# A change to a kernel

A Trainium2 kernel in raw Bass. Each change is traced through the code before it is run; then its result is given, and at the end why.

## The inputs

From the reference program:

~~~python
D_MODEL = 1024
BATCH = 1
SEQ = 1024
DEPTH = 1
N_MIXERS = 2
N_HGRN = (DEPTH + N_MIXERS - 1) // N_MIXERS
N_CONV = DEPTH // N_MIXERS
HGRN_EXPAND = 128
HGRN_HEADS = D_MODEL // HGRN_EXPAND
HGRN_DK = HGRN_EXPAND
HGRN_FDIM = HGRN_HEADS * HGRN_DK
HGRN_DV = D_MODEL // HGRN_HEADS
HGRN_CHUNK = 64
CONV_WIDTH = 31
FFN_CONV_WIDTH = 3
D_FF = 2816
N_MOD = 6
EPS = 1e-6
kernel_name = "hybrid_hgrn2_conformer_convffn_adaln"
_drawn_inputs = setup_inputs
def setup_inputs(seed: int = 0) -> dict:
    key = jax.random.key(seed)
    ks = jax.random.split(key, 24)
    D, F = D_MODEL, D_FF
    nrm = lambda k, shape, s: jax.random.normal(k, shape, jnp.float32) * s
    return {
        "x": nrm(ks[0], (BATCH, SEQ, D), 1.0),
        "c": nrm(ks[1], (BATCH, D), 1.0),
        "ada_w": nrm(ks[2], (DEPTH, D, N_MOD * D), 0.5 * D ** -0.5),
        "ada_b": nrm(ks[3], (DEPTH, N_MOD * D), 0.02),
        "pre_mix_g": 1.0 + nrm(ks[4], (DEPTH, D), 0.02),
        "post_mix_g": 1.0 + nrm(ks[5], (DEPTH, D), 0.02),
        "pre_ffn_g": 1.0 + nrm(ks[6], (DEPTH, D), 0.02),
        "post_ffn_g": 1.0 + nrm(ks[7], (DEPTH, D), 0.02),
        "hgrn_w_in": nrm(ks[8], (N_HGRN, D, 2 * HGRN_FDIM + 2 * D), D ** -0.5),
        "hgrn_lb_logits": nrm(ks[9], (DEPTH + 1, HGRN_FDIM), 1.0),
        "hgrn_gnorm_g": 1.0 + nrm(ks[10], (N_HGRN, HGRN_DV), 0.02),
        "hgrn_w_out": nrm(ks[11], (N_HGRN, D, D), D ** -0.5),
        "conv_w_in": nrm(ks[12], (N_CONV, D, 2 * D), D ** -0.5),
        "conv_b_in": nrm(ks[13], (N_CONV, 2 * D), 0.02),
        "conv_dw_w": nrm(ks[14], (N_CONV, CONV_WIDTH, D), CONV_WIDTH ** -0.5),
        "conv_dw_b": nrm(ks[15], (N_CONV, D), 0.02),
        "conv_ln_g": 1.0 + nrm(ks[16], (N_CONV, D), 0.02),
        "conv_ln_b": nrm(ks[17], (N_CONV, D), 0.02),
        "conv_w_out": nrm(ks[18], (N_CONV, D, D), D ** -0.5),
        "conv_b_out": nrm(ks[19], (N_CONV, D), 0.02),
        "ffn_w_up": nrm(ks[20], (DEPTH, D, 2 * F), D ** -0.5),
        "ffn_dw_w": nrm(ks[21], (DEPTH, FFN_CONV_WIDTH, 2 * F), FFN_CONV_WIDTH ** -0.5),
        "ffn_dw_b": nrm(ks[22], (DEPTH, 2 * F), 0.02),
        "ffn_w_down": nrm(ks[23], (DEPTH, F, D), F ** -0.5),
    }
def setup_inputs(seed=0):
    import zlib
    import numpy as np
    out = dict(_drawn_inputs(seed))
    spreads = {}
    factors = {'pre_mix_g': 7.453,
     'post_mix_g': 8.0,
     'pre_ffn_g': 20.739,
     'post_ffn_g': 34.09,
     'hgrn_gnorm_g': 8.0,
     'ffn_dw_b': 21.505}
    for name, (base, spread) in spreads.items():
        noise = np.random.default_rng([zlib.crc32(name.encode()), seed]).standard_normal(out[name].shape)
        drawn = base * np.exp(spread * noise) if base else spread * noise
        out[name] = __import__('jax').numpy.asarray(drawn.astype(out[name].dtype))
    for name, factor in factors.items():
        out[name] = (out[name] * factor).astype(out[name].dtype)
    return out
~~~

## The kernel

This version passes the check below. Parts that the changes do not touch are left out, as marked.

~~~python
from contextlib import ExitStack
import concourse.bass as bass
from concourse import mybir
ALU = mybir.AluOpType
ACT = mybir.ActivationFunctionType
F32 = mybir.dt.float32
F32R = mybir.dt.float32r
I32 = mybir.dt.int32
AX_X = mybir.AxisListType.X
P = 128
EPS = 1e-6
BANK = 512
class Tally:
    def __init__(self):
        self.base, self.n = 0, 0
    def up(self):
        self.n += 1
        return 1
    @property
    def now(self):
        return self.base + self.n
    def restart(self, base):
        self.base, self.n = base, 0
def hybrid_layer(nc, x, c, ada_w, ada_b, pre_mix_g, post_mix_g, pre_ffn_g, post_ffn_g,
                 w_in, lb_logits, gnorm_g, w_out, w_up, dw_w, dw_b, w_down, out):
    T, D = x.shape[1], x.shape[2]
    NT = T // P
    KD = D // P
    H = KD
    F = w_down.shape[1]
    FT = F // P
    TH = T // BANK
    LEVELS = 7
    MASKED = 5
    AC = BANK
    JH = KD // 2
    START_PIECES = 2 * D // AC
    PIECES = 6 * D // AC - START_PIECES
    CP = AC // P
# ... lines 40 to 47 left out
    Q_COL, F_COL, I_COL, G_COL = 0, D, 2 * D, 3 * D
    x1_rows = nc.dram_tensor("x_after_mixer", (NT, P, D), F32, kind="Internal").ap()
    ctx = ExitStack()
    with ctx:
        def sb(name, shape, dt=F32, where=None):
            return (where or ctx).enter_context(nc.sbuf_tensor(name, shape, dt))
        def sem(name):
            return ctx.enter_context(nc.semaphore(name))
        ident = sb("ident", [P, P])
        ones = sb("ones", [P, P])
        level_mask = sb("level_mask", [P, MASKED, P // 2])
        minus_half = sb("minus_half", [P, 8])
        VR = 7 * KD + 1
# ... lines 61 to 101 left out
        START_PE = 2
        START_COLS = [v * D + r * AC for r in range(2) for v in range(2)]
        start_acc = [ada_acc[:, :], states[:, 0:AC // P, :].rearrange("p n d -> p (n d)")]
        start_row = mod_flat[0:1, 0:AC]
        x_sb = oT
        vec_rows = tok[0:VR, 0, :]
        dw_rows = states[0:2 * FT, 0:4, :]
        h_f32 = [q_dec[:, 0:BANK], q_dec[:, BANK:T],
                 tok[:, 0:NT // 2, :].rearrange("p n d -> p (n d)"), tok[:, NT // 2:NT, :].rearrange("p n d -> p (n d)")]
        head.close()
        project = ExitStack()
        slabs = sb("slabs", [P, 3, D], F32, project)
        WO_EARLY = 5
# ... lines 115 to 118 left out
        def wo_split(k, part):
            return wo_early[:, k, part, :] if k < WO_EARLY else wo_late[:, k - WO_EARLY, part, :]
# ... lines 121 to 125 left out
        raw.close()
        wd_split0 = sb("wd_split0", [P, 2, BANK], F32R, up)
        wd_raw01 = sb("wd_raw01", [P, 2, BANK], F32, up)
        up_split = sb("up_split", [P, 2, 2, KD, P], F32R, up)
        act = sb("act", [P, FT, T], F32, up)
# ... lines 131 to 135 left out
        a_split1 = sb("a_split1", [P, 2, T], F32R, down)
        wd_split1 = sb("wd_split1", [P, 2, BANK], F32R, down)
        a_split2 = sb("a_split2", [P, 2, T], F32R, down)
        wd_split2 = sb("wd_split2", [P, 2, BANK], F32R, down)
        wd_raw23 = sb("wd_raw23", [P, 2, BANK], F32, down)
        y_gained = sb("y_gained", [P, NT, D], F32, down)
        down.close()
# ... lines 143 to 146 left out
        POOL_TILES = (1, 4)
        squares = act[:, NT:NT + NT // 2, :].rearrange("p n (two d) -> p (n two) d", two=2)
        ps = ctx.enter_context(nc.psum_tensor("ps", [P, 8, BANK], F32))
        def pair(n):
            return ps[:, 2 * n:2 * n + 2, :].rearrange("p a b -> p (a b)")
        UNITS = [(r * (KD // 2) + n, half) for r in range(2) for half in range(2) for n in range(KD // 2)]
        UNIT_BANK = [4, 5, 6, 2, 3] + [4 + u % 3 for u in range(NT + KD - 5)]
        UNIT_BEFORE = [max([v for v in range(u) if UNIT_BANK[v] == UNIT_BANK[u]], default=None)
                       for u in range(NT + KD)]
        TAKES = LEVELS + 2
        def masks(n):
            return 2 * n if n <= 2 else n + 2
# ... lines 159 to 181 left out
        c_sig = sem("c_sig")
        x_squared = sem("x_squared")
        x_mean = sem("x_mean")
        x_normed = sem("x_normed")
# ... lines 186 to 259 left out
        def _(sp):
# ... lines 261 to 270 left out
            def load_w(n, col):
                sp.dma_start(w_raw[:, n % 2, :, :], w_in_cols[:, :, col]).then_inc(w_in_arrived[n % 2], 16)
            def load_piece(p):
                for s in range(2):
                    if not isinstance(p, int) or p > 0:
                        sp.wait_ge(ada_used, 2 * p - 1 + s)
                    sp.dma_start(ada_raw[:, s, :, :], ada_cols[:, s * JH:(s + 1) * JH,
                                                               bass.ts(p + START_PIECES, AC)]).then_inc(ada_in[s], 16)
                    if s == 1:
                        if not isinstance(p, int) or p > 0:
                            sp.wait_ge(ada_summed, p)
                        sp.dma_start(ada_bias[:, :], ada_b[:, bass.ts(p + START_PIECES, AC)]).then_inc(ada_in[1], 16)
            for i in range(NT):
                sp.dma_start(x_sb[:, i, :], x_rows[i]).then_inc(x_in[i], 16)
            for m in range(2 * START_PIECES):
                before = m - len(ada_slot)
# ... lines 287 to 341 left out
            for kk in range(4):
                if kk == 0:
                    sp.wait_ge(up_lo[1], FT)
                if kk == 2:
                    sp.wait_ge(upped[1], FT)
                sp.dma_start(wd_raw[kk], w_down_rows[kk, :, 0:BANK]).then_inc(wd_in[kk], 16)
            with sp.Fori(1, FT // 4) as m:
                for s in range(4):
                    sp.wait_ge(wd_lo, 4 * m + s - 3)
                    sp.dma_start(wd_raw[s], w_down_rows[4 * m + s, :, 0:BANK]).then_inc(wd_in[s], 16)
            for s in range(2):
                sp.wait_ge(wd_lo, FT + s - 5)
                sp.dma_start(wd_raw[s], w_down_rows[FT - 2 + s, :, 0:BANK]).then_inc(wd_in[s], 16)
            for s in range(2):
                sp.wait_ge(wd_lo, FT + s - 3)
                sp.dma_start(wd_raw[2 + s], w_down_rows[s, :, BANK:D]).then_inc(wd_in[2 + s], 16)
            def load_right(m, s):
                sp.wait_ge(wd_lo, FT + 4 * m + s - 1)
                sp.dma_start(wd_raw[s], w_down_rows[4 * m + s + 2, :, BANK:D]).then_inc(wd_in[s], 16)
            with sp.Fori(0, FT // 4 - 2) as m:
                for s in range(4):
# ... lines 363 to 379 left out
        def _(pool):
            own = Tally()
            pool.memset(ident[:, :], 0.0).then_inc(pool_own, own.up())
            pool.memset(level_mask[:, :, :], 1.0).then_inc(pool_own, own.up())
            pool.memset(ones[:, :], 1.0).then_inc(consts_made, 1)
            pool.memset(minus_half[:, :], -0.5).then_inc(consts_made, 1)
            pool.wait_ge(pool_own, own.now)
# ... lines 387 to 426 left out
        def _(sa):
            for i in range(NT):
                sa.wait_ge(x_in[i], 16)
                if i > 0:
                    sa.wait_ge(x_squared, i)
                sa.activation(pair(0), x_sb[:, i, :], ACT.Square,
                              accum_out=tiny[:, 5, i:i + 1]).then_inc(x_squared, 1)
                if i == 1:
                    sa.wait_ge(lb_shifted, 1)
                    sa.activation(stat[:, 5:7, :], stat[:, 5:7, :], ACT.Exp).then_inc(lb_exp, 1)
                    sa.activation(cond[:, :], vec_cols[:, 0:KD], ACT.Sigmoid).then_inc(c_sig, 1)
            def split_w(n, s, load):
                sa.wait_ge(w_in_arrived[s], 16 * load)
                if not isinstance(n, int) or n >= 2:
                    sa.wait_ge(projected, n - 1)
                sa.activation(w_split[:, s, 0, :, :], w_raw[:, s, :, :], ACT.Copy).then_inc(w_hi, 1)
            def ada_row(p, dst):
                sa.wait_ge(ada_spread, p + 1)
                sa.activation(mod_flat[:, bass.ts(dst, AC)], ps[:, 6, :], ACT.Copy).then_inc(ada_rowed, 1)
            def copy_start(p):
                sa.wait_ge(start_rowed, p + 1)
                sa.activation(start_row, ps[0:1, 7, :], ACT.Copy).then_inc(start_copied, 1)
            copy_start(0)
            split_w(0, 0, 1)
            copy_start(1)
            for u, (k, half) in enumerate(UNITS):
# ... lines 453 to 455 left out
                if u >= 4:
                    sa.wait_ge(h_split, u - 3)
                for dst in (h_f32[u % 4], hT[:, 0, k, 0:BANK])[:2 - half]:
                    last = sa.activation(dst, ps[:, UNIT_BANK[u], :], ACT.Identity, bias=mix_shift[:, k:k + 1],
                                         scale=mix_scale[:, k:k + 1])
                last.then_inc(h_scaled, 1)
# ... lines 462 to 466 left out
            def sigmoid_f(h):
                sa.wait_ge(projected, 4 * h + 1)
                if not isinstance(h, int) or h > 0:
                    sa.wait_ge(sig_used, 3 * h)
                sa.activation(gate[:, :], pair(0), ACT.Sigmoid).then_inc(sig_done, 1)
            def head_front(h):
                sa.wait_ge(projected, 4 * h + 2)
                sa.wait_ge(sig_used, 3 * h + 1)
                sa.activation(gate[:, :], pair(1), ACT.Sigmoid).then_inc(sig_done, 1)
                split_w(4 * h + 3, 1, 2 * h + 2)
                sa.wait_ge(projected, 4 * h + 3)
                sa.wait_ge(sig_used, 3 * h + 2)
                sa.activation(gate[:, :], pair(0), ACT.Copy).then_inc(values_copied, 1)
            def head_values(h):
                sa.wait_ge(values_turned, h + 1)
                sa.activation(v_tok[:, :, :].rearrange("p n d -> p (n d)"), pair(3), ACT.Copy).then_inc(v_ready, 1)
            def sigmoid_g(h):
                sa.wait_ge(projected, 4 * h + 4)
                sa.activation(gate[:, :], pair(1), ACT.Sigmoid).then_inc(sig_done, 1)
            def head_keys(h):
                sa.wait_ge(keys_turned, h + 1)
                sa.activation(tok[:, :, :].rearrange("p n d -> p (n d)"), pair(3), ACT.Copy).then_inc(keys_ready, 1)
            def head_square(h):
                sa.wait_ge(o_ready, h + 1)
                sa.activation(tok[:, :, :].rearrange("p n d -> p (n d)"), pair(3), ACT.Square).then_inc(o_squared, 1)
# ... lines 492 to 504 left out
            def split_wo(k):
                sa.wait_ge(wo_in[k % 2], 16 * (k // 2 + 1))
                sa.activation(wo_split(k, 0), slabs[:, 1 + k % 2, :], ACT.Copy).then_inc(wo_hi, 1)
            def split_o(i, q):
                if not isinstance(i, int) or i > 0:
                    sa.wait_ge(o_used[q], i)
                sa.activation(o_split[:, q, 0, :, :],
                              oT[:, q * (KD // 2):(q + 1) * (KD // 2), bass.ts(i, P)],
                              ACT.Copy).then_inc(o_hi[q], 1)
# ... lines 514 to 527 left out
            def square_y(i, u):
                sa.wait_ge(o_used[1], i + 1)
                sa.activation(pair(3), pair(u), ACT.Square, accum_out=tiny[:, 6, 0:1]).then_inc(y_squared, 1)
            def scale_h2(i, ks=range(KD)):
                sa.wait_ge(x1_turned, i + 1)
                for k in ks:
                    done = sa.activation(norm_tile[:, k * P:(k + 1) * P], pair(2)[:, k * P:(k + 1) * P],
                                         ACT.Identity, bias=ffn_shift[:, k:k + 1], scale=ffn_scale[:, k:k + 1])
                done.then_inc(h2_scaled, 1)
            def norm_x1(i, u):
                sa.wait_ge(x1_made, i + 1)
                sa.activation(pair(3), mod_rows[:, 1 + u, :], ACT.Square,
                              accum_out=tiny[:, 7, 0:1]).then_inc(x1_squared, 1)
                if not isinstance(i, int) or i > 0:
                    sa.wait_ge(h2_split, i)
                sa.wait_ge(rooted, 2 + H + 2 * i + 2)
                sa.activation(norm_tile, mod_rows[:, 1 + u, :], ACT.Copy,
                              scale=stat[:, 3, 0:1]).then_inc(x1_normed, 1)
# ... lines 546 to 556 left out
            def mixer_tile(i, u):
                split_o(i + 1, 0)
                square_y(i, u)
                split_o(i + 1, 1)
                scale_h2(i - 1)
                norm_x1(i, u)
# ... lines 563 to 567 left out
            def split_up(j, s):
                sa.wait_ge(up_in[s], 16 * (j + 1))
                if not isinstance(j, int) or j > 0:
                    sa.wait_ge(upped[s], j)
                sa.activation(up_split[:, s, 0, :, :], up_raw[:, s, :, :], ACT.Copy).then_inc(up_hi[s], 1)
# ... lines 573 to 580 left out
            def first_tap(j, s, dst):
                ft = j + s * FT
                sa.wait_ge(upped[s], j + 1)
                if not isinstance(j, int) or j > 0:
                    sa.wait_ge(gated, j)
                sa.activation(dst, pair(s), ACT.Identity, bias=dw_cols[:, 3, bass.ds(ft, 1)],
                              scale=dw_cols[:, 2, bass.ds(ft, 1)]).then_inc(tap0[s], 1)
            def sigmoid_a(j):
                sa.wait_ge(conved[0], j + 1)
                sa.activation(sig_a, conv_a, ACT.Sigmoid).then_inc(a_sig, 1)
# ... lines 591 to 605 left out
            def split_down(kk, k, r, load, freed=lambda kk: kk - 1, s=None):
                s = r % 2 if s is None else s
                if freed:
                    sa.wait_ge(downed, freed(kk))
                sa.activation(a_split[s][:, 0, :], act[:, k, :], ACT.Copy).then_inc(a_hi, 1)
                sa.wait_ge(wd_in[r], 16 * load)
                sa.activation(wd_split[s][:, 0, :], wd_raw[r], ACT.Copy).then_inc(wd_hi, 1)
            def square_out(half, t):
                sa.wait_ge(y_bank, half * NT + t + 1)
                sa.activation(y_gained[:, t, 0:BANK] if half == 0 else squares[:, t, :], ps[:, t, :], ACT.Square,
                              accum_out=tiny[:, half, t:t + 1]).then_inc(out_squared, 1)
            sa.wait_ge(up_lo[1], FT)
# ... lines 618 to 647 left out
        def _(ve):
            own = Tally()
            def link(ins):
                ins.then_inc(dve_own, own.up())
                ve.wait_ge(dve_own, own.now)
            ve.wait_ge(vecs_turned, 1)
            ve.tensor_copy(vec_cols[:, :], ps[:, 4, 0:VR]).then_inc(vecs_copied, 1)
            ve.wait_ge(vecs_copied, 1)
            l0, l1 = vec_cols[:, 3 * KD:4 * KD], vec_cols[:, 4 * KD:5 * KD]
# ... lines 657 to 660 left out
            ve.wait_ge(dw_turned, 1)
            ve.tensor_copy(dw_cols[:, :, :].rearrange("p t n -> p (t n)"), ps[:, 5, 0:8 * FT]).then_inc(vecs_copied, 1)
            ve.wait_ge(lb_exp, 1)
            link(ve.tensor_tensor(stat[:, 7, :], e0, e1, ALU.add))
# ... lines 665 to 670 left out
            for r in range(2):
                some = slice(r * (NT // 2), (r + 1) * (NT // 2))
                ve.wait_ge(x_squared, (r + 1) * (NT // 2))
                ve.tensor_scalar(tiny[:, 0, some], tiny[:, 5, some], 1.0 / D, EPS,
                                 ALU.mult, ALU.add).then_inc(x_mean, 1)
                ve.wait_ge(rooted, r + 1)
                for i in range(r * (NT // 2), (r + 1) * (NT // 2)):
                    ve.tensor_scalar(x_sb[:, i, :], x_sb[:, i, :], stat[:, 0, i:i + 1], None,
                                     ALU.mult).then_inc(x_normed, 1)
            def split_w(n, s):
                ve.wait_ge(w_hi, n + 1)
                ve.tensor_tensor(w_split[:, s, 1, :, :], w_raw[:, s, :, :], w_split[:, s, 0, :, :].bitcast(F32),
                                 ALU.subtract).then_inc(w_lo, 1)
# ... lines 684 to 702 left out
            def start_piece(p):
                acc = start_acc[p % 2]
                ve.wait_ge(start_in[2 * p], 16)
                if p >= 2:
                    ve.wait_ge(start_rowed, p - 1)
                for j in range(KD - START_PE):
                    m = 2 * p + j // JH
                    if j == JH:
                        ve.wait_ge(start_in[m], 16)
                    src = ada_slot[m % len(ada_slot)][:, j % JH, :]
                    if j == 0:
                        ins = ve.tensor_scalar(acc, src, cond[:, j:j + 1], None, ALU.mult)
                    else:
                        ins = ve.scalar_tensor_tensor(out=acc, in0=src, scalar=cond[:, j:j + 1],
                                                      in1=acc, op0=ALU.mult, op1=ALU.add)
                    if j < KD - START_PE - 1:
                        link(ins)
                ins.then_inc(start_summed, 1)
            def start_mod(p):
                some = slice(p // 2 * CP, (p // 2 + 1) * CP)
                first = 5 * KD + p % 2 * KD + p // 2 * CP
                bias = vec_cols[:, first:first + CP]
                ve.wait_ge(start_turned, p + 1)
                if p % 2 == 0:
                    ve.tensor_tensor(mix_shift[:, some], ps[:, 7, 0:CP], bias, ALU.add).then_inc(mix_made, 1)
                else:
                    link(ve.scalar_tensor_tensor(out=mix_scale[:, some], in0=ps[:, 7, 0:CP], scalar=1.0, in1=bias,
                                                 op0=ALU.add, op1=ALU.add))
                    ve.tensor_tensor(mix_scale[:, some], mix_scale[:, some],
                                     vec_cols[:, KD:2 * KD][:, some], ALU.mult).then_inc(mix_made, 1)
            def modulation(shift, scale, gain):
                ve.tensor_copy(shift[:, :], ps[:, 1, 0:KD])
                return ve.scalar_tensor_tensor(out=scale[:, :], in0=ps[:, 1, KD:2 * KD], scalar=1.0, in1=gain,
                                               op0=ALU.add, op1=ALU.mult)
            def split_units(first, end):
                for u in range(first, end):
                    k, half = UNITS[u]
                    hi, lo = (hT[:, part, k, half * BANK:(half + 1) * BANK] for part in range(2))
                    ve.wait_ge(h_scaled, u + 1)
                    if half == 1:
                        link(ve.tensor_copy(hi, h_f32[u % 4]))
                    ve.tensor_tensor(lo, h_f32[u % 4], hi.bitcast(F32), ALU.subtract).then_inc(h_split, 1)
# ... lines 745 to 757 left out
            def forget(h):
                ve.wait_ge(sig_done, 3 * h + 1)
                ve.tensor_scalar(f_dec[:, :], gate[:, :], high[:, bass.ds(h, 1)], low[:, bass.ds(h, 1)],
                                 ALU.mult, ALU.add).then_inc(sig_used, 1)
            def chunks(ap):
                return ap[:, :].rearrange("p (c t) -> p c t", t=P)
            def halves(n):
                return pair(n + 1).rearrange("p (c g t) -> p c g t", g=2, t=P // 2)
            def mask_diagonal(n):
                some = slice(n - 1, P, 2)
                ve.copy_predicated(chunks(scores)[:, :, some],
                                   ident[:, some].bitcast(I32).unsqueeze(1).broadcast_to((P, NT, P // 2)),
                                   halves(n)[:, :, 0, :]).then_inc(masked, 1)
            def mask(n, bank_n):
                half = 1 << (n - 1)
                if n > MASKED:
                    for b in range(P // (2 * half)):
                        left = 2 * b * half
                        last = ve.tensor_copy(
                            chunks(scores)[left:left + half, :, left + half:left + 2 * half],
                            ps[left:left + half, bank_n, :].rearrange(
                                "p (c t) -> p c t", t=P // 2)[:, :, b * half:(b + 1) * half])
                    last.then_inc(masked, 1)
                    return
                ve.copy_predicated(
                    scores[:, :].rearrange("p (n two w) -> p n two w", two=2, w=half)[:, :, 1, :],
                    level_mask[:, n - 1, :].bitcast(I32).unsqueeze(1).broadcast_to((P, NT, P // 2)),
                    ps[:, bank_n, :].rearrange("p (n w) -> p n w", w=half) if n > 2 else
                    halves(n)[:, :, 1, :]).then_inc(masked, 1)
            TOTAL_AT = [None, 0] + [T - (T >> (j - 1)) for j in range(2, LEVELS + 1)]
            def total(j):
                n = T >> j
                return f_dec[:, :] if j == 0 else totals[:, TOTAL_AT[j]:TOTAL_AT[j] + n]
            def next_total(j):
                tj = total(j).rearrange("p (n two) -> p n two", two=2)
                ve.tensor_tensor(total(j + 1).unsqueeze(2), tj[:, :, 0:1], tj[:, :, 1:2], ALU.mult)
# ... lines 794 to 818 left out
            def head_start(h):
                ve.wait_ge(sig_used, 3 * h + 1)
                ve.tensor_scalar(k_dec[:, :], f_dec[:, :], -1.0, 1.0, ALU.mult, ALU.add)
                ve.wait_ge(sig_done, 3 * h + 2)
                ve.tensor_tensor(q_act[:, :], pair(1), gate[:, :], ALU.mult).then_inc(sig_used, 1)
                ve.wait_ge(sig_used, 3 * h + 2)
                ve.tensor_tensor(q_dec[:, :], q_act[:, :], f_dec[:, :], ALU.mult).then_inc(decayed, 1)
                split_w(4 * h + 3, 1)
                for n in (1, 2):
                    take_level(h, n)
            def gate_out(h):
                ve.wait_ge(sig_done, 3 * h + 3)
                ve.tensor_tensor(g_act[:, :], pair(1), gate[:, :], ALU.mult).then_inc(sig_used, 1)
            def head_states(h):
                tot = total(LEVELS)
                kv = pair(2).rearrange("p (c d) -> p c d", d=P)
                ve.wait_ge(chunk_kv, h + 1)
                link(ve.tensor_copy(states[:, 0, :], kv[:, 0, :]))
                for ch in range(1, NT - 1):
                    ins = ve.scalar_tensor_tensor(out=states[:, ch, :], in0=states[:, ch - 1, :],
                                                  scalar=tot[:, ch:ch + 1], in1=kv[:, ch, :],
                                                  op0=ALU.mult, op1=ALU.add)
                    if ch < NT - 2:
                        link(ins)
                ins.then_inc(states_ready, 1)
            def head_norm(h, meanwhile=()):
                o = pair(3).rearrange("p (c d) -> p c d", d=P)
                ve.wait_ge(o_squared, h + 1)
                link(ve.reduce_sum(tiny[:, 2, :], tok[:, :, :], axis=AX_X))
                ve.tensor_scalar(tiny[:, 1, :], tiny[:, 2, :], 1.0 / P, EPS, ALU.mult, ALU.add).then_inc(o_mean, 1)
                for step in meanwhile:
                    step()
                ve.wait_ge(rooted, h + 3)
                ve.tensor_tensor(tok[:, :, :], o, stat[:, 1, :].unsqueeze(2).broadcast_to((P, NT, P)),
                                 ALU.mult).then_inc(o_normed, 1)
            def head_end(h):
                ve.wait_ge(o_turned, h + 1)
                ve.wait_ge(sig_used, 3 * h + 3)
                ve.scalar_tensor_tensor(out=oT[:, h, :], in0=pair(2), scalar=vec_cols[:, 7 * KD:VR],
                                        in1=g_act[:, :], op0=ALU.mult, op1=ALU.mult).then_inc(head_out, 1)
# ... lines 859 to 879 left out
            def split_wo(k):
                ve.wait_ge(wo_hi, k + 1)
                ve.tensor_tensor(wo_split(k, 1), slabs[:, 1 + k % 2, :], wo_split(k, 0).bitcast(F32),
                                 ALU.subtract).then_inc(wo_lo, 1)
            def split_o(i, q):
                ve.wait_ge(o_hi[q], i + 1)
                ve.tensor_tensor(o_split[:, q, 1, :, :],
                                 oT[:, q * (KD // 2):(q + 1) * (KD // 2), bass.ts(i, P)],
                                 o_split[:, q, 0, :, :].bitcast(F32), ALU.subtract).then_inc(o_lo[q], 1)
# ... lines 889 to 918 left out
            def make_x1(i, u, times):
                x1 = mod_rows[:, 1 + u, :]
                ve.wait_ge(y_squared, i + 1)
                ve.tensor_scalar(tiny[:, 2, 0:1], tiny[:, 6, 0:1], 1.0 / D, EPS,
                                 ALU.mult, ALU.add).then_inc(y_mean, 1)
                if not isinstance(times, int) or times > 0:
                    ve.wait_ge(x1_stored[u], 16 * times)
                ve.wait_ge(rooted, 2 + H + 2 * i + 1)
                link(ve.scalar_tensor_tensor(out=x1, in0=pair(u), scalar=stat[:, 2, 0:1], in1=mod_rows[:, 0, :],
                                             op0=ALU.mult, op1=ALU.mult))
                ve.wait_ge(xt_in[u], 16 * (times + 1))
                ve.tensor_tensor(x1, x1, slabs[:, 1 + u, :], ALU.add).then_inc(x1_made, 1)
            def mean_x1(i):
                ve.wait_ge(x1_squared, i + 1)
                ve.tensor_scalar(tiny[:, 3, 0:1], tiny[:, 7, 0:1], 1.0 / D, EPS,
                                 ALU.mult, ALU.add).then_inc(x1_mean, 1)
            def split_h2(i, ks=slice(0, KD), scaled=1):
                h2 = norm_tile.rearrange("p (k t) -> p k t", t=P)[:, ks]
                hi, lo = hT[:, 0, ks, bass.ts(i, P)], hT[:, 1, ks, bass.ts(i, P)]
                ve.wait_ge(h2_scaled, i + scaled)
                link(ve.tensor_copy(hi, h2))
                ve.tensor_tensor(lo, h2, hi.bitcast(F32), ALU.subtract).then_inc(h2_split, 1)
# ... lines 941 to 943 left out
            def mixer_tile(i, u, times):
                split_o(i + 1, 0)
                make_x1(i, u, times)
                split_o(i + 1, 1)
                split_h2(i - 1)
                mean_x1(i)
# ... lines 950 to 958 left out
            def split_up(j, s):
                ve.wait_ge(up_hi[s], j + 1)
                ve.tensor_tensor(up_split[:, s, 1, :, :], up_raw[:, s, :, :],
                                 up_split[:, s, 0, :, :].bitcast(F32), ALU.subtract).then_inc(up_lo[s], 1)
# ... lines 963 to 969 left out
            def more_taps(j, s, dst):
                ft = j + s * FT
                ve.wait_ge(tap0[s], j + 1)
                link(ve.scalar_tensor_tensor(out=dst[:, 1:T], in0=pair(s)[:, 0:T - 1],
                                             scalar=dw_cols[:, 1, bass.ds(ft, 1)], in1=dst[:, 1:T],
                                             op0=ALU.mult, op1=ALU.add))
                ve.scalar_tensor_tensor(out=dst[:, 2:T], in0=pair(s)[:, 0:T - 2],
                                        scalar=dw_cols[:, 0, bass.ds(ft, 1)], in1=dst[:, 2:T],
                                        op0=ALU.mult, op1=ALU.add).then_inc(conved[s], 1)
            def gate_ffn(j):
                ve.wait_ge(conved[1], j + 1)
                link(ve.tensor_tensor(conv_b, conv_b, conv_a, ALU.mult))
                ve.wait_ge(a_sig, j + 1)
                ve.tensor_tensor(act[:, j, :], conv_b, sig_a, ALU.mult).then_inc(gated, 1)
            base, per = own.now, 3
            with ve.Fori(0, FT - 1) as j:
                own.restart(base + j * per)
                more_taps(j, 0, conv_a)
                split_up(j + 1, 0)
                more_taps(j, 1, conv_b)
                split_up(j + 1, 1)
                gate_ffn(j)
                assert own.n == per
            own.restart(base + (FT - 1) * per)
            more_taps(FT - 1, 0, conv_a)
            def split_down(kk, k, r, s=None):
                s = r % 2 if s is None else s
                ve.wait_ge(a_hi, kk + 1)
                ve.tensor_tensor(a_split[s][:, 1, :], act[:, k, :], a_split[s][:, 0, :].bitcast(F32),
                                 ALU.subtract).then_inc(a_lo, 1)
                ve.wait_ge(wd_hi, kk + 1)
                ve.tensor_tensor(wd_split[s][:, 1, :], wd_raw[r], wd_split[s][:, 0, :].bitcast(F32),
                                 ALU.subtract).then_inc(wd_lo, 1)
            split_down(0, 0, 0)
            more_taps(FT - 1, 1, conv_b)
            split_down(1, 1, 1)
            gate_ffn(FT - 1)
            split_down(2, 2, 2)
            split_down(3, 3, 3)
            with ve.Fori(1, FT // 4) as m:
                for r in range(4):
                    split_down(4 * m + r, 4 * m + r, r)
            split_down(FT - 2, FT - 2, 0)
            split_down(FT - 1, FT - 1, 1)
            split_down(FT, 0, 2)
            g2 = mod_rows[:, 3, :]
            for t in range(NT):
                ve.wait_ge(out_squared, t + 1)
                ve.tensor_tensor(y_gained[:, t, 0:BANK], ps[:, t, :], g2[:, 0:BANK], ALU.mult).then_inc(left_kept, 1)
            split_down(FT + 1, 1, 3)
            ve.tensor_scalar(tiny[:, 5, :], tiny[:, 0, :], 1.0 / D, EPS, ALU.mult, ALU.add).then_inc(left_mean, 1)
            with ve.Fori(0, FT // 4 - 1) as m:
                for r in range(4):
                    split_down(FT + 2 + 4 * m + r, 4 * m + r + 2, r)
            for r in range(3):
                split_down(2 * FT - 4 + r, FT - 4 + r, r)
            split_down(2 * FT - 1, FT - 1, 3, 2)
            def finish(t):
                ve.wait_ge(right_kept, t + 1)
                ve.wait_ge(out_rooted, t + 1)
                ve.wait_ge(x1_back[t], 16)
                ve.scalar_tensor_tensor(out=out_sb[:, t, :], in0=y_gained[:, t, :], scalar=stat[:, 4, t:t + 1],
                                        in1=out_sb[:, t, :], op0=ALU.mult, op1=ALU.add).then_inc(out_made, 1)
            ve.wait_ge(left_mean, 1)
            for t in range(NT):
                ve.wait_ge(out_squared, NT + t + 1)
                ve.tensor_tensor(y_gained[:, t, BANK:D], ps[:, t, :], g2[:, BANK:D], ALU.mult).then_inc(right_kept, 1)
                ve.scalar_tensor_tensor(out=tiny[:, 4, t:t + 1], in0=tiny[:, 1, t:t + 1], scalar=1.0 / D,
                                        in1=tiny[:, 5, t:t + 1], op0=ALU.mult, op1=ALU.add).then_inc(out_mean, 1)
                if t > 0 and t - 1 not in POOL_TILES:
                    finish(t - 1)
            finish(NT - 1)
        @block.tensor
        def _(pe):
            HI, LO = 0, 1
            PARTS = ((HI, HI), (HI, LO), (LO, HI))
            def turn(dst, src, n=P):
                return pe.transpose(dst, src, ident[0:n, 0:n])
            pe.wait_ge(consts_made, 3 + MASKED + 1)
            pe.wait_ge(vec_in, 16 * 6)
            turn(ps[:, 4, 0:VR], vec_rows, VR).then_inc(vecs_turned, 1)
            pe.wait_ge(dw_in, 32)
            for t in range(4):
                last = turn(ps[:, 5, 2 * FT * t:2 * FT * (t + 1)], dw_rows[:, t, :], 2 * FT)
            last.then_inc(dw_turned, 1)
            def spread(p):
                pe.wait_ge(ada_summed, p + 1)
                pe.matmul(ps[:, 6, :], ones[:, :], ada_acc[:, :], start=True, stop=True).then_inc(ada_spread, 1)
            def turn_mods(row):
                for v in range(2):
                    for k in range(KD):
                        last = turn(ps[:, 1, v * KD + k:v * KD + k + 1],
                                    mod_rows[0:1, row + v, k * P:(k + 1) * P], 1)
                last.then_inc(mod_turned, 1)
            def project_tile(s, half, k):
                for n, (a, b) in enumerate(PARTS):
                    last = pe.matmul(ps[:, 2 * s + half, :], w_split[:, s, a, k, :],
                                     hT[:, b, k, half * BANK:(half + 1) * BANK],
                                     start=(k == 0 and n == 0), stop=(k == KD - 1 and n == 2))
                return last
            def project_quarter(s, half, kh, done=None):
                for k in range(kh * (KD // 2), (kh + 1) * (KD // 2)):
                    last = project_tile(s, half, k)
                if done is not None:
                    last.then_inc(done, 1)
            def group(s, quarter, n, freed=None, count=None):
                if quarter == 0:
                    pe.wait_ge(w_lo, n + 1)
                    if freed is not None:
                        pe.wait_ge(freed, count)
                project_quarter(s, quarter // 2, quarter % 2, projected if quarter == 3 else None)
            def chunk(ap, ch):
                return ap[:, ch * P:(ch + 1) * P]
            def level(h, n, bank_n, masked_n=None):
                half = 1 << (n - 1)
                pe.wait_ge(decayed, 8 * h + n)
                if masked_n is not None:
                    pe.wait_ge(masked, TAKES * h + masks(masked_n))
                for ch in range(NT):
                    if n <= 2:
                        fours = q_rows[:, :, n - 1 + ch * P:n - 1 + (ch + 1) * P].rearrange(
                            "p g (n w) -> p g n w", w=2 * n)
                        last = pe.matmul(chunk(pair(n + 1), ch), chunk(k_dec, ch), fours[:, :, :, 0:n],
                                         start=True, stop=True)
                        continue
                    if n <= MASKED:
                        moving = chunk(q_dec, ch).rearrange("p (n two w) -> p n two w", two=2, w=half)[:, :, 1, :]
                        last = pe.matmul(ps[:, bank_n, ch * (P // 2):(ch + 1) * (P // 2)], chunk(k_dec, ch), moving,
                                         start=True, stop=True)
                        continue
                    for b in range(P // (2 * half)):
                        left, at = 2 * b * half, ch * (P // 2) + b * half
                        last = pe.matmul(ps[left:left + half, bank_n, at:at + half],
                                         chunk(k_dec, ch)[:, left:left + half],
                                         chunk(q_dec, ch)[:, left + half:left + 2 * half], start=True, stop=True)
                last.then_inc(scored, 1)
            def turn_values(h):
                pe.wait_ge(values_copied, h + 1)
                pe.wait_ge(masked, TAKES * h + masks(2))
                for ch in range(NT):
                    last = turn(chunk(pair(3), ch), chunk(gate, ch))
                last.then_inc(values_turned, 1)
            def turn_keys(h):
                pe.wait_ge(decayed, 8 * h + 8)
                pe.wait_ge(v_ready, h + 1)
                for ch in range(NT):
                    last = turn(chunk(pair(3), ch), chunk(k_dec, ch))
                last.then_inc(keys_turned, 1)
            def keys_values(h):
                pe.wait_ge(keys_ready, h + 1)
                pe.wait_ge(masked, TAKES * h + TAKES)
                for ch in range(NT - 1):
                    last = pe.matmul(chunk(pair(2), ch), tok[:, ch, :], v_tok[:, ch, :], start=True, stop=True)
                last.then_inc(chunk_kv, 1)
            def outputs(h):
                pe.wait_ge(ada_rowed, h + 1)
                pe.wait_ge(states_ready, h + 1)
                for ch in range(NT):
                    last = pe.matmul(chunk(pair(3), ch), chunk(scores, ch), v_tok[:, ch, :],
                                     start=True, stop=(ch == 0))
                    if ch > 0:
                        last = pe.matmul(chunk(pair(3), ch), chunk(q_dec, ch), states[:, ch - 1, :],
                                         start=False, stop=True)
                last.then_inc(o_ready, 1)
            def turn_outputs(h):
                pe.wait_ge(o_normed, h + 1)
                for ch in range(NT):
                    last = turn(chunk(pair(2), ch), tok[:, ch, :])
                last.then_inc(o_turned, 1)
            def turn_unit(u):
                k, half = UNITS[u]
                pe.wait_ge(x_normed, (half + 1) * (NT // 2))
                if UNIT_BEFORE[u] is not None:
                    pe.wait_ge(h_scaled, UNIT_BEFORE[u] + 1)
                for n in range(NT // 2):
                    last = turn(ps[:, UNIT_BANK[u], n * P:(n + 1) * P],
                                x_sb[:, half * (NT // 2) + n, k * P:(k + 1) * P])
                last.then_inc(x_turned, 1)
            def start_piece(p):
                m = 2 * p + 1
                row = ps[0:1, 7, :]
                pe.wait_ge(start_in[m], 16)
                if p > 0:
                    pe.wait_ge(mix_made, p)
                for k in range(KD - START_PE, KD):
                    pe.matmul(row, cond[:, k:k + 1], ada_slot[m % len(ada_slot)][:, k - JH, :],
                              start=(k == KD - START_PE), stop=False)
                pe.wait_ge(start_summed, p + 1)
                pe.matmul(row, ones[:, 0:1], start_acc[p % 2], start=False, stop=True).then_inc(start_rowed, 1)
            def turn_start(p):
                pe.wait_ge(start_copied, p + 1)
                for tile in range(CP):
                    last = turn(ps[:, 7, tile:tile + 1], start_row[:, tile * P:(tile + 1) * P], 1)
                last.then_inc(start_turned, 1)
            def start_products(s, half, ks):
                pe.wait_ge(w_lo, s + 1)
                for k in ks:
                    if s == 0:
                        pe.wait_ge(h_split, UNITS.index((k, half)) + 1)
                    last = project_tile(s, half, k)
                if (half, k) == (1, KD - 1):
                    last.then_inc(projected, 1)
            first, second = range(KD // 2), range(KD // 2, KD)
            pe.wait_ge(vecs_copied, 2)
            for u in range(4):
                turn_unit(u)
            pe.matmul(ps[:, 7, :], ones[:, :], x_sb[:, 0, 0:BANK], start=True, stop=True)
            turn_unit(4)
            pe.wait_ge(cond_made, 1)
            start_piece(0)
            turn_start(0)
            start_piece(1)
            turn_start(1)
            for u in (5, 6, 7):
                turn_unit(u)
            start_piece(2)
            start_products(0, 0, first)
            turn_start(2)
            for u in (8, 9, 10):
                turn_unit(u)
            start_products(1, 0, first)
            start_piece(3)
            start_products(0, 1, first[:1])
            turn_start(3)
            start_products(0, 1, first[1:])
            turn_unit(11)
            start_products(1, 1, first[:2])
            turn_unit(12)
            start_products(1, 1, first[2:])
            turn_unit(13)
            start_products(0, 0, second[:1])
            turn_unit(14)
            start_products(0, 0, second[1:2])
            turn_unit(15)
            start_products(0, 0, second[2:])
            start_products(0, 1, second)
            start_products(1, 0, second)
            start_products(1, 1, second)
            def head_first_half(h):
                for quarter in range(4):
                    group(0, quarter, 4 * h + 2, sig_done, 3 * h + 1)
                    if quarter == 1:
                        level(h, 1, None)
                    if quarter == 2:
                        level(h, 2, None)
                    if quarter == 3:
                        level(h, 3, 4, 1)
                for quarter in range(4):
                    group(1, quarter, 4 * h + 3, sig_used, 3 * h + 2)
                    if quarter == 0:
                        turn_values(h)
                        level(h, 4, 5)
                    if quarter == 1:
                        level(h, 5, 4, 3)
                    if quarter == 2:
                        level(h, 6, 5, 4)
                    if quarter == 3:
                        level(h, 7, 4, 5)
            with pe.Fori(0, H - 1) as h:
                head_first_half(h)
                for quarter in range(4):
                    group(0, quarter, 4 * h + 4, values_copied, h + 1)
                    if quarter == 0:
                        turn_keys(h)
                    if quarter == 1:
                        keys_values(h)
                    if quarter == 2:
                        spread(h)
                    if quarter == 3:
                        outputs(h)
                for quarter in range(4):
                    group(1, quarter, 4 * h + 5, sig_used, 3 * h + 3)
                    if quarter == 2:
                        turn_outputs(h)
            def mix_out(i, u, q, kqs=range(KD // 2), first=False):
                pe.wait_ge(o_lo[q], i + 1)
                for kq in kqs:
                    k = q * (KD // 2) + kq
                    if first:
                        pe.wait_ge(wo_lo, k + 1)
                    for half in range(2):
                        for n, (a, b) in enumerate(PARTS):
                            last = pe.matmul(ps[:, 2 * u + half, :], o_split[:, q, a, kq, :],
                                             wo_split(k, b)[:, half * BANK:(half + 1) * BANK],
                                             start=(k == 0 and n == 0), stop=(k == KD - 1 and n == 2))
                if kqs[-1] == KD // 2 - 1:
                    last.then_inc(o_used[q], 1)
            last_head = H - 1
            head_first_half(last_head)
            pe.wait_ge(v_ready, H)
            spread(PIECES - 1)
            pe.wait_ge(ada_rowed, PIECES)
            turn_keys(last_head)
            turn_mods(1)
            keys_values(last_head)
            pe.wait_ge(mods_made, 2)
            mix_out(0, 0, 0, range(0, 2), True)
            outputs(last_head)
            mix_out(0, 0, 0, range(2, 4), True)
            pe.wait_ge(sig_used, 3 * H)
            mix_out(1, 1, 0, range(0, 1))
            turn_outputs(last_head)
            mix_out(1, 1, 0, range(1, 3))
            mix_out(0, 0, 1, first=True)
            mix_out(1, 1, 0, range(3, 4))
            mix_out(1, 1, 1)
            def turn_x1(i):
                pe.wait_ge(x1_normed, i + 1)
                for k in range(KD):
                    last = turn(chunk(pair(2), k), chunk(norm_tile, k))
                last.then_inc(x1_turned, 1)
            turn_x1(0)
            with pe.Fori(0, NT // 2 - 1) as ii:
                for u in range(2):
                    i = 2 * ii + 2 + u
                    pe.wait_ge(x1_made, 2 * ii + u + 1)
                    for q in range(2):
                        mix_out(i, u, q)
                    turn_x1(i - 1)
            def up_half(s, half, done=None, ks=range(KD)):
                for k in ks:
                    for n, (a, b) in enumerate(PARTS):
                        last = pe.matmul(ps[:, 2 * s + half, :], up_split[:, s, a, k, :],
                                         hT[:, b, k, half * BANK:(half + 1) * BANK],
                                         start=(k == 0 and n == 0), stop=(k == KD - 1 and n == 2))
                if done is not None:
                    last.then_inc(done, 1)
            pe.wait_ge(x1_made, NT - 1)
            pe.wait_ge(up_lo[0], 1)
            pe.wait_ge(h2_split, NT // 2)
            up_half(0, 0)
            pe.wait_ge(x1_made, NT)
            pe.wait_ge(up_lo[1], 1)
            up_half(1, 0, ks=range(0, KD // 2))
            turn_x1(NT - 1)
            up_half(1, 0, ks=range(KD // 2, KD))
            pe.wait_ge(h2_split, NT)
            up_half(0, 1, ks=range(0, KD // 2))
            pe.wait_ge(h2_split, NT + 1)
            up_half(0, 1, upped[0], range(KD // 2, KD))
            up_half(1, 1, upped[1])
            with pe.Fori(1, FT) as j:
                for s in range(2):
                    pe.wait_ge(up_lo[s], j + 1)
                    pe.wait_ge(conved[s], j)
                    up_half(s, 0)
                    up_half(s, 1, upped[s])
            def down_tile(s, t, start, stop):
                for n, (a, b) in enumerate(PARTS):
                    last = pe.matmul(ps[:, t, :], a_split[s][:, a, t * P:(t + 1) * P], wd_split[s][:, b, :],
                                     start=(start and n == 0), stop=(stop and n == 2))
                return last
            def down_step(kk, s):
                pe.wait_ge(wd_lo, kk + 1)
                for t in range(NT):
                    last = down_tile(s, t, False, False)
                last.then_inc(downed, 1)
            def down_half(half):
                base = half * FT
                pe.wait_ge(wd_lo, base + 1)
                for t in (4, 5, 6, 7, 0, 1, 2, 3) if half == 0 else range(NT):
                    if half == 1:
                        pe.wait_ge(left_kept, t + 1)
                    elif t in (0, 2):
                        pe.wait_ge(conved[t // 2], FT)
                    last = down_tile(0, t, True, False)
                last.then_inc(downed, 1)
                down_step(base + 1, 1)
                with pe.Fori(1, FT // 2 - 2) as kk:
                    for s in range(2):
                        down_step(base + 2 * kk + s, s)
                down_step(base + FT - 4, 0)
                if half == 0:
                    down_step(base + FT - 3, 1)
                    down_step(base + FT - 2, 0)
                    pe.wait_ge(wd_lo, base + FT)
                    for t in range(NT):
                        down_tile(1, t, False, True).then_inc(y_bank, 1)
                    return
                ready = {1: FT - 2, 0: FT - 1, 2: FT}
                for s, t in ([(1, t) for t in range(5)] + [(0, t) for t in range(3)] + [(2, t) for t in range(3)] +
                             [(0, 3), (2, 3), (0, 4), (2, 4)] + [(s, t) for t in range(5, NT) for s in (1, 0, 2)]):
                    if s in ready:
                        pe.wait_ge(wd_lo, base + ready.pop(s))
                    last = down_tile(s, t, False, s == 2)
                    if s == 2:
                        last.then_inc(y_bank, 1)
            down_half(0)
            down_half(1)
_INS = ["x", "c", "ada_w", "ada_b", "pre_mix_g", "post_mix_g", "pre_ffn_g", "post_ffn_g", "hgrn_w_in",
        "hgrn_lb_logits", "hgrn_gnorm_g", "hgrn_w_out", "ffn_w_up", "ffn_dw_w", "ffn_dw_b", "ffn_w_down"]
def kernel(**inputs):
    import numpy as _np
    import concourse.bacc as _bacc
    from concourse import mybir as _mybir
    from concourse.bass_utils import run_bass_kernel_spmd as _run
    nc = _bacc.Bacc("TRN2", target_bir_lowering=False, num_devices=1)
    arrays, args = {}, []
    for name in _INS:
        a = _np.ascontiguousarray(inputs[name])
        arrays[f"in_{name}"] = a
        args.append(nc.dram_tensor(f"in_{name}", a.shape, _mybir.dt.from_np(a.dtype), kind="ExternalInput").ap())
    shape = arrays["in_x"].shape
    args.append(nc.dram_tensor("out_x", shape, _mybir.dt.from_np(_np.dtype("float32")), kind="ExternalOutput").ap())
    hybrid_layer(nc, *args)
    r = _run(nc, [arrays], core_ids=[0])
    return r.results[0]["out_x"]
~~~

## The check

Each version is built for the chip and then run in the instruction-level simulator with its race detector on. The run must end, and the outputs must be finite and agree with the reference within bounds. A version can fail by a data race, a semaphore race, a deadlock, NaN or inf, wrong values, a read of memory that it has not written, or a refusal by the build. The simulator fills memory that was never written with NaN and refuses most reads of bytes that still belong to an earlier tile.

## Change 1, to the kernel above

~~~diff
--- before.py
+++ after.py
@@ -1169,17 +1169,24 @@
                     last = project_tile(s, half, k)
                 if (half, k) == (1, KD - 1):
                     last.then_inc(projected, 1)
+            def keep_warm(n):
+                for _ in range(n):
+                    pe.matmul(ps[:, 1, :], ones[:, :], x_sb[:, 0, 0:BANK], start=True, stop=True)
             first, second = range(KD // 2), range(KD // 2, KD)
             pe.wait_ge(vecs_copied, 2)
             for u in range(4):
                 turn_unit(u)
-            pe.matmul(ps[:, 7, :], ones[:, :], x_sb[:, 0, 0:BANK], start=True, stop=True)
+            pe.wait_ge(x_squared, NT)
+            keep_warm(1)
             turn_unit(4)
             pe.wait_ge(cond_made, 1)
             start_piece(0)
             turn_start(0)
+            keep_warm(3)
             start_piece(1)
+            keep_warm(1)
             turn_start(1)
+            keep_warm(3)
             for u in (5, 6, 7):
                 turn_unit(u)
             start_piece(2)
~~~

### Trace

1. The diff, in order.
 - Hunk a defines `keep_warm(n)`: n matmuls into `ps[:, 1, :]` (bank 1, 128 partitions), stationary `ones`, moving `x_sb[:, 0, 0:BANK]`.
 - Hunk b removes one matmul of the same operands into bank 7.
 - Hunk c adds `pe.wait_ge(x_squared, NT)` and `keep_warm(1)` before `turn_unit(4)`.
 - Hunk d adds `keep_warm(3)` after `turn_start(0)`, `keep_warm(1)` after `start_piece(1)`, and `keep_warm(3)` after `turn_start(1)`.

2. Legality and names. `ones` is [128, 128] F32 and `x_sb[:, 0, 0:512]` is [128, 512] F32. The output is 512 fp32, exactly one bank, as the Trainium skill requires in its PSUM rules. All names are visible in the tensor block: `x_squared` comes from `sem("x_squared")`, and `x_sb` is used by `turn_unit`.

3. Does the new wait end? NT = 1024/128 = 8. ScalarE issues `.then_inc(x_squared, 1)` for i = 0..7, so the total is exactly 8. At i == 1 it waits `lb_shifted`, which VectorE gives after `vecs_turned`; PE did that turn earlier. `dw_turned` is earlier too. No printed line makes a Square depend on PE work after unit 3. UNITS gives u = 0..3 as half 0 and u = 4..7 as half 1, so `turn_unit(4)` already needs `x_normed` 8. VectorE reaches that only after `ve.wait_ge(x_squared, 8)`. The new wait asks for nothing that the next instruction did not already need, so no cycle appears.

4. Could the count be met by other increments? Each Square with i > 0 waits `x_squared` i, so the increments are chained: trip 1 after 1, trip 4 after 4, trip 7 after 7. Value 8 means that all eight have completed.

5. Bank 1 against ScalarE. `sa.activation(pair(0), x_sb[:, i, :], ACT.Square...)` writes banks 0 and 1. Without a wait, the first warm matmul could collide with Squares 4..7. The wait for 8 orders it after the last one. ScalarE next touches `pair(0)` in `sigmoid_f`, behind `projected` 1, which PE raises after every warm matmul. MATMULs start and complete in program order, so that read is ordered.

6. Bank 1 against VectorE. Printed start work uses bank 4 (`vecs_turned`), bank 5 (`dw_turned`), and bank 7 (`start_mod`). `modulation` reads bank 1 after the later `turn_mods`. GpSimd cannot access PSUM. ScalarE's unit evacuations use banks 4, 5, 6, 2, 3 and then 4..6; none is bank 1.

7. Is a live result in bank 1 lost? Its first real group is `start_products(0, 1, first[:1])`, issued after `start_piece(3)`, hence after all eight warm matmuls (1+3+1+3). At k = 0, n = 0 it has `start=True`, which clears the bits and overwrites. The last warm matmul is before unit 5, so no projection group is open then.

8. Does anything depend on the removed bank 7 write? `start_piece(0)` writes `ps[0:1, 7, :]` with `start=True` over 512 columns, then accumulates without it. `copy_start` reads only that row. `turn_start` writes `ps[:, 7, 0..3]` on 128 partitions, and `start_mod` reads columns 0:4. Every byte read is written first.

9. The warm matmuls between bank 7 steps: `keep_warm(1)` after `start_piece(1)` runs while ScalarE copies bank 7, but it writes bank 1. The `stop=True` of `start_piece(1)` is already issued, so no bank 7 group is open either. The matmuls carry no increment, so no semaphore count shifts.

10. The moving operand. VectorE rewrites `x_sb[:, 0, :]` in place once; `turn_unit(0)` waits `x_normed` 4, so tile 0 is finished. Do later reads meet an overwrite? `x_sb` is `oT`; columns 0:512 of tile 0 are last used for units 0..3, so a later read is a real extension. The printed writer is `head_end`, behind `o_turned`, far down the PE queue. The views of `ada_slot` are not printed. Columns 512:1024 of the same tile are still read by units 8..11. `ones` is finished behind `consts_made`, and no printed line rewrites it.

11. Weighing. The riskiest access is the write to bank 1 beside ScalarE's Squares; `pe.wait_ge(x_squared, NT)` closes it. The bank's later use restarts with `start=True`. The extended read of `x_sb` rests on `head_end` being its next printed writer. No fault emerges from the printed lines, and the forecast is a pass.

Verdict before the run: it passes the check (chance of passing: 93 in 100).

### Result

The version passed the check.

## Why change 1 passed

A near version failed with a data race:

~~~text
PsumBankConflict: PSUM bank conflict (core 0): PE WRITE(ps) and the earlier Activation WRITE(ps) both use PSUM bank 1, partitions 0-31, and nothing orders them: the earlier instruction is Activation instruction #10 and engine PE is only synchronized with Activation instructions through #6.
Prior Instruction I-514 : ACT Activation wait:S[x_squared]>=7 out=[dt.float32@ps_set:[[4096, 128], [1, 1024]], dt.float32@tiny_set+47:[[64, 128], [1, 1]]] in=[dt.float32@oT_set+7168:[[8192, 128], [1, 1024]], 0, 1, 0] func=ActivationFunctionType.Square  update:S[x_squared]++1
[cut]
~~~

From that version to this one:

~~~diff
--- before.py
+++ after.py
@@ -1177,4 +1177,5 @@
             for u in range(4):
                 turn_unit(u)
+            pe.wait_ge(x_squared, NT)
             keep_warm(1)
             turn_unit(4)
~~~

The easiest place to break was the first warm matmul. It moved from bank 7 to `ps[:, 1, :]`, and ScalarE's Squares write `pair(0)`, which is banks 0 and 1. The removed matmul used bank 7, which none of these Squares touches.

`turn_unit(0)` to `turn_unit(3)` wait only for `x_normed` 4. VectorE gives that after `x_squared` 4, so PE is ordered only behind the Squares of tiles 0 to 3. Counted with the Exp and Sigmoid issued at i == 1, these are Activation instructions #1 to #6, the message's "only synchronized with Activation instructions through #6". Instruction #10 waits `x_squared` >= 7 and reads `oT_set+7168`, which is 7*1024: the Square of tile 7.

`pe.wait_ge(x_squared, NT)` is the only line that differs. Value 8 comes only after that last Square, so all eight warm matmuls follow it. The wait cannot hang: the next `turn_unit(4)` needs `x_normed` 8, which already rests on `x_squared` 8.

Afterwards `start_products(0, 1, first[:1])` restarts bank 1 with `start=True`, and `sigmoid_f` reads it behind `projected`.

The deciding rule is stated by the message and, for the chip, by the Trainium skill's PSUM page: two engines must be ordered per bank and quadrant.

The trace in hindsight. Step 5 decided it: it named the collision with Squares 4..7 that the near version's message reports for tile 7, and step 3 showed that the wait adds no cycle.

Step 10 has one slip: columns 0:512 "are last used for units 0..3". In the kernel before the change, the removed bank 7 matmul also read `x_sb[:, 0, 0:BANK]` after unit 3. The seven later warm reads are still an extension.

Steps 3, 6 and 10 rested partly on lines left out, such as the views of `ada_slot`. The pass settles in the simulator the doubt whether something there rewrites `x_sb` tile 0 under a warm matmul.

To carry over. When a filler matmul is moved to another PSUM bank, find every other engine's pending read or write of that bank, counting a `pair(n)` as two banks, and check that a wait already passed on PE covers the last of them on each engine.
